# A change to a kernel

A Trainium2 kernel in Tile. Each change is traced through the code before it is run; then its result is given, and at the end why.

## The inputs

From the reference program:

~~~python
D_MODEL = 2048
BATCH = 1
SEQ = 256
DEPTH = 1
N_META = 16
Q_BLOCK = 128
HEAD_DIM = 128
FOX_HEADS = 6
FOX_W = FOX_HEADS * HEAD_DIM
DIFF_HEADS = 4
DIFF_QK = 64
DIFF_V = 128
DIFF_W = DIFF_HEADS * DIFF_V
CONV_CH = 768
CONV_WIDTH = 31
MIX_W = FOX_W + DIFF_W + CONV_CH
D_FF = 5632
FFN_CONV = 3
EPS = 1e-6
SUBLN_EPS = 1e-5
FOX_SCALE = HEAD_DIM ** -0.5
DIFF_SCALE = DIFF_QK ** -0.5
O_FQ = 0
O_FK = O_FQ + FOX_W
O_FV = O_FK + FOX_W
O_FF = O_FV + FOX_W
O_DQ = O_FF + FOX_HEADS
O_DK = O_DQ + DIFF_HEADS * 2 * DIFF_QK
O_DV = O_DK + DIFF_HEADS * 2 * DIFF_QK
O_CG = O_DV + DIFF_W
N_IN = O_CG + 2 * CONV_CH
CHUNK = 64
ROPE_THETA = 500000.0
NEG_INF = -1e30
N_BRANCHES = 2
MLA_HEADS = 8
MLA_NOPE = 128
MLA_ROPE = 64
MLA_V = 128
MLA_Q_RANK = 512
MLA_KV_RANK = 256
DSA_HEADS = 8
DSA_KV_HEADS = 2
DSA_GROUP = DSA_HEADS // DSA_KV_HEADS
DSA_HEAD_DIM = 128
DSA_ROT = DSA_HEAD_DIM // 4
IDX_HEADS = 16
IDX_DIM = 64
IDX_ROT = IDX_DIM // 4
DSA_TOPK_MAX = 256
PEER_HEADS = 8
def setup_inputs(seed=0):
    out = dict(first_inputs(seed))
    for name, value in second_inputs(seed + 1).items():
        if name != "x":
            out[name + "_2"] = value
    return out
def setup_inputs(seed=0):
    import zlib
    import numpy as np
    out = dict(_drawn_inputs(seed))
    spreads = {}
    factors = {'ln_b': 3.564,
     'norm_mix_g_2': 5.789,
     'mla_q_norm_g_2': 8.0,
     'mla_kv_norm_g_2': 8.0,
     'norm_ffn_g_2': 26.897,
     'norm_final_g_2': 31.453}
    for name, (base, spread) in spreads.items():
        noise = np.random.default_rng([zlib.crc32(name.encode()), seed]).standard_normal(out[name].shape)
        drawn = base * np.exp(spread * noise) if base else spread * noise
        out[name] = __import__('jax').numpy.asarray(drawn.astype(out[name].dtype))
    for name, factor in factors.items():
        out[name] = (out[name] * factor).astype(out[name].dtype)
    return out
~~~

## The kernel

This version passes the check below. Parts that the changes do not touch are left out, as marked.

~~~python
from collections import deque
import numpy as np
import concourse.bass as bass
import concourse.tile as tile
from concourse import mybir
F32 = mybir.dt.float32
F32R = mybir.dt.float32r
BF16 = mybir.dt.bfloat16
I32 = mybir.dt.int32
U32 = mybir.dt.uint32
AF = mybir.ActivationFunctionType
OP = mybir.AluOpType
AX = mybir.AxisListType
P = 128
D = 2048
NKT = D // P
# ... lines 17 to 19 left out
T = 256
NEG = -1e30
MARK = -3e38
EPS = 1e-6
SUBLN_EPS = 1e-5
FOX_H, DIFF_H, CONV_T, TAPS = 6, 4, 6, 31
FF_T = 44
MLA_H, DSA_H, IDX_H = 8, 8, 16
PEER_H, TOPK = 8, 16
NE_T = 128
# ... lines 30 to 32 left out
DSA_SCALE = P ** -0.5
# ... lines 34 to 37 left out
def _order(ms, ks, group):
    ms = list(ms)
    out = [(m, k) for k in ks for m in ms[:group]]
    for m in ms[group:]:
        out += [(m, k) for k in ks]
    return out
def _tiles_in1():
    t = []
    for step in "D0 a0 g0 a1 g1 a2 g2 f0 F0 a4 g4 D1 a3 g3 F1 a5 g5 D2 F2 D3 F3 F4 F5".split():
        i = int(step[1])
        if step[0] == "D":
# ... lines 49 to 57 left out
    + [("dk", i) for i in range(2)] + [("dv", i) for i in range(2)]
    + [("iq", i) for i in range(8)] + [("dq", i) for i in range(8)]
)
N2A = len(TILES_IN2)
TILES_IN2 = TILES_IN2 + [(g, m) for m in range(NKT) for g in ("g0", "g1")]
# ... lines 63 to 71 stand in the diff
    + [(("qr", 0), k) for k in range(4)]
    + [(("kn", 0), k) for k in range(2)] + [(("kn", 1), k) for k in range(2)]
)
def _order_br():
    out = []
# ... lines 77 to 82 left out
S_OUT2 = _order(range(NKT), range(NKT), 1)
S_PQ = _order(range(PEER_H), range(NKT), 4)
S_U = _order(range(NE_T), range(NKT), 1)
# ... lines 86 to 104 left out
for _n, _c in [("dw", TAPS * CONV_T), ("bdw", CONV_T), ("lng", CONV_T), ("lnb", CONV_T), ("fconv", 3 * FF_T),
# ... lines 106 to 109 left out
class Stream:
    RAHEAD = RAW_BUFS - 1
    SAHEAD = 3
    def __init__(self, nc, raw_pool, split_pool, plan):
        self.nc, self.rp, self.sp, self.plan = nc, raw_pool, split_pool, plan
        self.i = self.nd = self.ns = 0
        self.raw, self.parts = {}, {}
    def load(self):
        t = self.rp.tile([P, 8, P], F32, name="raw")
        self.nc.sync.dma_start(t.rearrange("p a b -> p (a b)"), self.plan[self.nd])
        self.raw[self.nd] = t
        self.nd += 1
    def _split(self):
        c, half = divmod(self.ns, 2)
        src = self.raw[c][:, 4 * half:4 * half + 4, :]
        hi = self.sp.tile([P, 4, P], F32R, name="whi")
        lo = self.sp.tile([P, 4, P], F32R, name="wlo")
        self.nc.scalar.copy(hi, src)
        self.nc.vector.tensor_tensor(out=lo, in0=src, in1=hi.bitcast(F32), op=OP.subtract)
# ... lines 129 to 132 left out
    def split_ahead(self, n):
        while self.ns <= n:
            self._split()
    def next(self):
        i = self.i
        self.i += 1
        while self.nd < len(self.plan) and self.nd <= i // 2 + self.RAHEAD:
            self.load()
        while self.ns < 2 * len(self.plan) and self.ns <= i + self.SAHEAD:
            self._split()
        return self.parts.pop(i)
class Lanes:
    def __init__(self):
        self.seq, self.par, self.rate, self.credit = {}, [], {}, {}
    def add(self, lane, gen, rate=1.0):
# ... lines 148 to 152 left out
    def _advance(self, lane):
        q = self.seq[lane]
        while q:
# ... lines 156 to 161 left out
    def pump_post(self):
        self.par = [g for g in self.par if next(g, self) is not self]
    def pump(self):
        self.pump_post()
        for lane in list(self.seq):
            self.credit[lane] = min(self.credit[lane] + self.rate[lane], self.rate[lane] + 1)
            while self.credit[lane] >= 1:
# ... lines 169 to 171 left out
    def drain(self, lane=None):
        for name in ([lane] if lane else list(self.seq)):
            while self._advance(name):
# ... lines 175 to 177 left out
    def drain_post(self):
        while self.par:
            self.pump_post()
def _run(g):
    for _ in g:
        pass
def _body(tc, A, out, tap=None, stop=None):
    nc = tc.nc
    V, S, G, PE = nc.vector, nc.scalar, nc.gpsimd, nc.tensor
    PSUM = bass.MemoryType.PSUM
    pools = []
    def open_pool(name, bufs=1, **kw):
        cm = tc.tile_pool(name=name, bufs=bufs, reuse_waits="tile", **kw)
        p = cm.__enter__()
        pools.append((p, cm))
        return p
    def close_pool(p):
        i = next(i for i, (q, _) in enumerate(pools) if q is p)
        pools.pop(i)[1].__exit__(None, None, None)
    base = open_pool("base")
    epst = base.tile([P, 2], F32, name="epst")
    ident = base.tile([P, P], F32, name="ident")
# ... lines 200 to 204 left out
    V.memset(epst[:, 0:1], EPS)
# ... lines 206 to 210 left out
    splitp = open_pool("split", bufs=4)
    bigx = open_pool("bigx")
    accp = open_pool("acc", bufs=4, space=PSUM)
    atp = open_pool("att", bufs=1, space=PSUM)
    ring = open_pool("ring", bufs=4, side="right")
    nrm = open_pool("nrm", bufs=2, side="right")
    g1p = open_pool("g1p", bufs=1, side="right")
    gv1 = g1p.tile([P, NGV_ALL - NGV], F32, name="gv1")
    def chunks(name):
        return [A[name][i] for i in range(A[name].shape[0])]
    plan = chunks("w_in1") + chunks("w_out1") + chunks("w_gu") + chunks("w_dn")
    ca, cm = chunks("w_in2a"), chunks("w_mla")
    plan += ca[:20] + chunks("w_uv") + cm[:4] + ca[20:40] + cm[4:] + ca[40:] + chunks("w_in2b") + chunks("w_br") + chunks("w_out2") + chunks("w_pq")
    plan += chunks("w_u")
    plan += [A["peer_v"][e * P:(e + 1) * P, c * 1024:(c + 1) * 1024] for e in range(NE_T) for c in range(2)]
    st = Stream(nc, rawp, splitp, plan)
    lanes = Lanes()
    def finish():
        while pools:
            close_pool(pools[-1][0])
    def mm3(ps, wh, wl, xh, xl, first, last):
        PE.matmul(ps, wh, xh, start=first, stop=False)
        PE.matmul(ps, wh, xl, start=False, stop=False)
        PE.matmul(ps, wl, xh, start=False, stop=last)
    def mmc(ps, wh, wl, xhl, first, last):
        if not last:
# ... lines 237 to 241 left out
    def gemm(slots, mm, done, pre=None, after=None):
        left = {}
        for m, _ in slots:
            left[m] = left.get(m, 0) + 1
        total = dict(left)
        live = {}
        for s0 in range(0, len(slots), 4):
            if pre is not None:
                pre(s0 // 4)
# ... lines 251 to 257 stand in the diff
                if last:
                    done(m, live.pop(m))
            lanes.pump()
    def evac_sum(pool, ps, dst, scale=1.0):
        t = pool.tile([P, T], F32, name="evt")
        S.activation(t, ps[:, T:2 * T], AF.Copy, scale=scale)
        V.scalar_tensor_tensor(out=dst, in0=ps[:, 0:T], scalar=scale, in1=t, op0=OP.mult, op1=OP.add)
    def warm_sqrt():
        S.activation(epst[:, 1:2], epst[:, 0:1], AF.Sqrt)
    def newton_steps(dst, ss, v, t, count, eps):
        V.tensor_scalar(v, ss, 1.0 / count, eps, OP.mult, OP.add)
        V.tensor_scalar(dst.bitcast(I32), v.bitcast(I32), -0.5, float(0x5F3759DF), OP.mult, OP.add)
        yield
        for _ in range(3):
            V.tensor_tensor(out=t, in0=dst, in1=dst, op=OP.mult)
            V.scalar_tensor_tensor(out=t, in0=t, scalar=-0.5, in1=v, op0=OP.mult, op1=OP.mult)
            V.scalar_tensor_tensor(out=dst, in0=t, scalar=1.5, in1=dst, op0=OP.add, op1=OP.mult)
            yield
    class SumSq:
        def __init__(self, pool, n, name, acc=None):
            self.pool, self.n = pool, n
            self.acc = acc if acc is not None else pool.tile([P, n], F32, name="ssacc" + name, tag="ssacc")
            self.first = True
            self.sq = deque()
        def square(self, src):
            if self.first:
                S.activation(self.acc, src, AF.Square)
# ... lines 285 to 288 left out
        def accumulate(self):
            if self.sq:
                G.tensor_tensor(out=self.acc, in0=self.acc, in1=self.sq.popleft(), op=OP.add)
# ... lines 292 to 294 left out
        def parts(self):
            p = [self.acc] + list(self.sq)
            self.sq.clear()
            return p
        def rstd(self, dst, count, tag="o"):
            parts = self.parts()
            ps = atp.tile([P, 512], F32, name=tag, bufs=2 if tag == "s" else 1)[:, 0:self.n]
            for i, t in enumerate(parts):
                PE.matmul(ps, ones, t, start=i == 0, stop=i == len(parts) - 1)
            std = nrm.tile([P, self.n], F32, name="std", bufs=1)
            S.activation(std, ps, AF.Sqrt, bias=epst[:, 0:1], scale=1.0 / count)
            V.reciprocal(dst, std)
        def rstd_rows(self, count, eps):
            w, g = {T: (128, 2), T1: (86, 3)}[self.n]
            parts = self.parts()
            ps = atp.tile([P, 512], F32, name="o")
            for j in range(g):
                for i, t in enumerate(parts):
# ... lines 313 to 315 left out
            yield from newton_steps(r, ps[0:w, 0:g], v, t, count, eps)
            self.dg = nrm.tile([P, T1], F32, name="rdg", bufs=1)[0:w, 0:self.n].rearrange("p (a b) -> p a b", a=g)
            V.tensor_tensor(out=self.dg, in0=ident[0:w, 0:w].unsqueeze(1).broadcast_to([w, g, w]),
                            in1=r.unsqueeze(2).broadcast_to([w, g, w]), op=OP.mult)
        def rstd_cols(self, dst):
            w, g = self.dg.shape[0], self.dg.shape[1]
            ps = atp.tile([P, 512], F32, name="o")
# ... lines 323 to 337 stand in the diff
    def split_lo(src, g, hi, lo):
        V.scalar_tensor_tensor(out=lo, in0=src, scalar=g, in1=hi.bitcast(F32), op0=OP.mult, op1=OP.subtract)
    def split_scaled(src, g, hi, lo):
        S.activation(hi, src, AF.Identity, scale=g)
        V.scalar_tensor_tensor(out=lo, in0=src, scalar=g, in1=hi.bitcast(F32), op0=OP.mult, op1=OP.subtract)
    def split(src, hi, lo):
        S.copy(hi, src)
        V.tensor_tensor(out=lo, in0=src, in1=hi.bitcast(F32), op=OP.subtract)
# ... lines 346 to 348 left out
    Y = bigx.tile([P, 2, NKT, T1], F32R, name="Y", tag="X")
# ... lines 350 to 352 left out
    for k0, k1, n in ((0, 2, 1), (2, 4, 1), (4, 8, 1), (8, 12, 0), (12, 16, 0)):
        nc.sync.dma_start(x0[:, k0:k1, :], A["x0T"][:, k0:k1, :])
        for _ in range(n):
# ... lines 356 to 375 left out
    def consts_a():
        for _ in range(4):
            yield
        S.dma_start(gv1, A["gv"][:, NGV:NGV_ALL])
        S.dma_start(ident, A["ident"])
# ... lines 381 to 385 left out
        for _ in range(4):
            yield
        V.tensor_copy(identb, ident)
        V.tensor_copy(maskA, mf)
        yield
        V.tensor_copy(selq, sf.unsqueeze(2).broadcast_to([70, FOX_H, T0]))
        V.tensor_scalar(selk, sf.unsqueeze(2).broadcast_to([70, FOX_H, 88]), -1.0, None, OP.mult)
# ... lines 393 to 395 left out
        V.tensor_tensor(out=t[:, 0, :], in0=lamv[:, 0, :], in1=lamv[:, 1, :], op=OP.mult)
        V.tensor_tensor(out=t[:, 1, :], in0=lamv[:, 2, :], in1=lamv[:, 3, :], op=OP.mult)
        V.tensor_reduce(small[:, 0:2], t, AX.X, OP.add)
        yield
        S.activation(small[:, 2:4], small[:, 0:2], AF.Exp)
        V.tensor_tensor(out=small[:, 4:5], in0=small[:, 3:4], in1=small[:, 2:3], op=OP.subtract)
# ... lines 402 to 404 left out
    U = {}
    cacc = {}
    conv_done = set()
    def conv_dve(i):
        acc, u = cacc[i], U[i]
        o = GV["dw"][0] - NGV + i * TAPS
        V.tensor_scalar(acc, u[:, TS:TS + T1], gv1[:, o:o + 1], gcol("bdw", i), OP.mult, OP.add)
        yield
        for k in range(1, TAPS):
            V.scalar_tensor_tensor(out=acc, in0=u[:, TS + k:TS + k + T1], scalar=gv1[:, o + k:o + k + 1], in1=acc,
# ... lines 415 to 418 left out
    def conv_pool(i):
        acc, u = cacc[i], U[i]
        o = GV["dw"][0] - NGV + i * TAPS
        S.activation(acc, u[:, TS:TS + T1], AF.Identity, scale=gv1[:, o:o + 1], bias=gcol("bdw", i))
        for k in range(1, TAPS):
            pr = wk.tile([P, T1], F32, name="pr", bufs=2)
            S.activation(pr, u[:, TS + k:TS + k + T1], AF.Identity, scale=gv1[:, o + k:o + k + 1])
            G.tensor_tensor(out=acc, in0=acc, in1=pr, op=OP.add)
# ... lines 427 to 429 left out
    def o_free():
        while held[0]:
            yield
    def conv_ln():
        while len(conv_done) < CONV_T:
# ... lines 435 to 441 left out
        G.tensor_tensor(out=s, in0=cacc[0], in1=cacc[1], op=OP.add)
        yield
        for i in range(2, CONV_T):
            G.tensor_tensor(out=s, in0=s, in1=cacc[i], op=OP.add)
            yield
        yield from o_free()
        ps = atp.tile([P, 512], F32, name="o")
        PE.matmul(ps[:, 0:T1], ones, s, start=True, stop=True)
        mean = tmp()
        S.activation(mean, ps[:, 0:T1], AF.Copy, scale=1.0 / 768)
        yield
        ss = SumSq(nrm, T1, "ln", tmp())
        for i in range(CONV_T):
            G.tensor_tensor(out=cacc[i], in0=cacc[i], in1=mean, op=OP.subtract)
# ... lines 456 to 459 left out
        yield from ss.rstd_rows(768, EPS)
# ... lines 461 to 521 left out
        V.tensor_tensor(out=dg, in0=ident[0:88, 0:88].unsqueeze(1).broadcast_to([88, 3, 88]),
                        in1=st_[0:88, 6:9].unsqueeze(2).broadcast_to([88, 3, 88]), op=OP.mult)
# ... lines 524 to 595 left out
        V.tensor_tensor(out=d2, in0=ident[0:88, 0:88].unsqueeze(1).broadcast_to([88, 3, 88]),
                        in1=st2[0:88, 3:6].unsqueeze(2).broadcast_to([88, 3, 88]), op=OP.mult)
# ... lines 598 to 623 left out
        V.tensor_tensor(out=dg, in0=ident[0:88, 0:88].unsqueeze(1).broadcast_to([88, 3, 88]),
                        in1=st_[0:88, 3:6].unsqueeze(2).broadcast_to([88, 3, 88]), op=OP.mult)
# ... lines 626 to 637 left out
        V.tensor_tensor(out=z, in0=ps[0:FOX_H, 0:T0], in1=rstd1[0:FOX_H, :], op=OP.mult)
# ... lines 639 to 642 left out
        S.activation(a, a, AF.Exp, scale=-1.0)
        S.activation(a, a, AF.Ln, bias=1.0)
        yield
        V.tensor_scalar(z, z, 0.0, None, OP.min)
        V.tensor_tensor(out=z, in0=z, in1=a, op=OP.subtract)
# ... lines 648 to 657 left out
    def done_in1(m, ps):
# ... lines 659 to 664 left out
        elif kind == "gt":
# ... lines 666 to 669 left out
            def rest(t=t, u=u, i=i):
                S.activation(t, t, AF.Tanh, scale=0.5)
                G.memset(u[:, 0:30], 0.0)
# ... lines 673 to 693 left out
        elif kind == "dk":
# ... lines 695 to 698 left out
            G.memset(ta[64:128, :], 0.0)
            G.memset(tb[0:64, :], 0.0)
# ... lines 701 to 709 left out
    def pre_in1(s):
# ... lines 711 to 717 left out
        if s == NKT - 2:
            ss1.rstd(rstd1, D)
    gemm(S_IN1, lambda m, ps, wh, wl, k, f, l: mm3(ps[:, 0:T0], wh, wl, hn[:, 0, k, :], hn[:, 1, k, :], f, l),
# ... lines 721 to 729 left out
    def mm_out1(m, ps, wh, wl, k, f, l):
        while k not in ready:
            lanes.pump()
        mm3(ps[:, 0:T1], wh, wl, Y[:, 0, k, :], Y[:, 1, k, :], f, l)
    def done_out1(m, ps):
        if m == NKT - 2:
            warm_sqrt()
# ... lines 737 to 740 left out
    gemm(S_OUT1, mm_out1, done_out1)
# ... lines 742 to 747 left out
    rm = nrm.tile([P, T1], F32, name="rstd")
    ssm.rstd(rm, D)
    hres = open_pool("hres", bufs=1, side="right")
    h1 = hres.tile([P, NKT, T1], F32, name="h1")
    hn2 = bigx.tile([P, NKT, 2, T1], F32R, name="hn2", tag="X")
    ssh = SumSq(nrm, T1, "h")
    rstd2 = nrm.tile([P, T1], F32, name="rstd")
    def h1_add(k):
        V.scalar_tensor_tensor(out=m1[:, k, :], in0=m1[:, k, :], scalar=gcol("post_mix", k), in1=rm, op0=OP.mult, op1=OP.mult)
        (V if k < 2 else G).tensor_tensor(out=h1[:, k, :], in0=x0[:, k, TS:T0], in1=m1[:, k, :], op=OP.add)
    def h1_hi(k):
        split_hi(h1[:, k, :], gcol("pre_ffn", k), hn2[:, k, 0, :])
        ssh.square(h1[:, k, :])
    def h1_lo(k):
# ... lines 762 to 764 left out
    def ffn_pools():
# ... lines 766 to 771 left out
        F["a"] = F["act"].tile([P, FF_T, 2, T], F32R, name="act")
    def mm_gu(m, ps, wh, wl, k, f, l):
# ... lines 774 to 777 left out
    def gate_done(i, ps):
        w = F["w"]
        g = w.tile([P, T1], F32, name="g", bufs=3)
        V.tensor_tensor(out=g, in0=ps[:, 0:T1], in1=rstd2, op=OP.mult)
# ... lines 782 to 784 left out
        S.activation(c, g[:, 0:T], AF.Identity, scale=gv1[:, o:o + 1])
        V.scalar_tensor_tensor(out=c, in0=g[:, 1:1 + T], scalar=gv1[:, o + 1:o + 2], in1=c, op0=OP.mult, op1=OP.add)
        V.scalar_tensor_tensor(out=c, in0=g[:, 2:2 + T], scalar=gv1[:, o + 2:o + 3], in1=c, op0=OP.mult, op1=OP.add)
        yield
        S.activation(c, c, AF.Silu)
        G.tensor_tensor(out=c, in0=c, in1=rstd2[:, T1 - T:T1], op=OP.mult)
        F["s", i] = c
# ... lines 792 to 798 stand in the diff
            yield
        V.tensor_tensor(out=u, in0=u, in1=F.pop(("s", i)), op=OP.mult)
        yield
        split(u, F["a"][:, i, 0, :], F["a"][:, i, 1, :])
        F["r", i] = True
    def post_now(gen):
        if next(gen, lanes) is not lanes:
            lanes.post(gen)
# ... lines 807 to 813 stand in the diff
    C1 = 6.28125
    C2 = float(np.float32(2 * np.pi - C1))
    C3 = float(2 * np.pi - C1 - C2)
    MAGIC = 12582912.0
    PI_IN = float(np.nextafter(np.float32(np.pi), np.float32(0)))
    def tables():
# ... lines 820 to 826 left out
        for _ in range(4):
# ... lines 828 to 832 left out
        for j, kind in enumerate(("mla", "dsa", "idx")):
# ... lines 834 to 837 left out
            V.tensor_scalar(n, n, MAGIC, None, OP.subtract)
# ... lines 839 to 846 left out
            S.activation(sn, r, AF.Sin, scale=gcol("sign", j))
            S.activation(r, r, AF.Abs)
            S.activation(co, r, AF.Sin, scale=-1.0, bias=half_pi)
# ... lines 850 to 855 left out
    def mm_dn(m, ps, wh, wl, k, f, l):
        while ("r", k) not in F:
            lanes.pump_post()
        mmc(ps, wh, wl, F["a"][:, k, :, :], f, l)
    def done_dn(m, ps):
        nonlocal m2
        if m == NKT - 2:
            warm_sqrt()
        if m2 is None:
            m2 = bigx.tile([P, NKT, T], F32, name="m2", tag="X")
# ... lines 866 to 869 left out
    gemm(S_DN, mm_dn, done_dn)
# ... lines 871 to 876 left out
    rm2 = nrm.tile([P, T], F32, name="rstd")
    ssm2.rstd(rm2, D)
    stB = open_pool("stB")
    wb = None
    x2d = [tc.dram_tile([P, T], F32, name=f"x2d{k}") for k in range(NKT)]
    xhl = stB.tile([P, NKT, 2, T], F32R, name="xhl2", tag="xhl")
    ssx = SumSq(nrm, T, "x2")
    rstdx = nrm.tile([P, T], F32, name="rstd")
    def x2_add(k):
        res = h1[:, k, T1 - T:T1]
        V.scalar_tensor_tensor(out=m2[:, k, :], in0=m2[:, k, :], scalar=gcol("post_ffn", k), in1=rm2, op0=OP.mult, op1=OP.mult)
        (V if k < 2 else G).tensor_tensor(out=res, in0=res, in1=m2[:, k, :], op=OP.add)
    def x2_hi(k):
        res = h1[:, k, T1 - T:T1]
        split_hi(res, gcol("mix2", k), xhl[:, k, 0, :])
        ssx.square(res)
    def x2_lo(k):
# ... lines 894 to 900 stand in the diff
        nonlocal wb
        close_pool(hres)
        close_pool(g1p)
        wb = open_pool("wkB", bufs=2)
    def rope(q, kind, r0, r1):
        while kind not in tabs:
# ... lines 907 to 909 left out
        for b in range(r0, r1, 64):
            G.tensor_tensor(out=t[b:b + 32, :], in0=q[b + 32:b + 64, :], in1=sn[b + 32:b + 64, :], op=OP.mult)
            G.tensor_tensor(out=t[b + 32:b + 64, :], in0=q[b:b + 32, :], in1=sn[b:b + 32, :], op=OP.mult)
            yield
        G.tensor_tensor(out=q[r0:r1, :], in0=q[r0:r1, :], in1=co[r0:r1, :], op=OP.mult)
        G.tensor_tensor(out=q[r0:r1, :], in0=q[r0:r1, :], in1=t[r0:r1, :], op=OP.add)
        yield
    B = {}
    def evac_norm(ps, dst, scale=1.0):
        t = wb.tile([P, T], F32, name="evt")
        S.copy(t, ps[:, T:2 * T])
        V.tensor_tensor(out=dst, in0=ps[:, 0:T], in1=t, op=OP.add)
        yield
        V.scalar_tensor_tensor(out=dst, in0=dst, scalar=scale, in1=rstdx, op0=OP.mult, op1=OP.mult)
# ... lines 924 to 927 left out
    def lat_done(i, ps):
        yield from evac_norm(ps, cq[:, i, :])
        grp = "q" if i < 4 else "kv"
        if grp not in ssq:
            ssq[grp] = SumSq(nrm, T, grp)
# ... lines 933 to 938 stand in the diff
            yield from ssq[grp].rstd_rows(512 if i == 3 else 256, EPS)
            yield
            yield
            ssq[grp].rstd_cols(r)
# ... lines 943 to 948 left out
            B["lat", grp] = True
    def padded_pair(src, name, r0):
        a = stB.tile([P, T], F32, name=name + "A")
        b = stB.tile([P, T], F32, name=name + "B")
# ... lines 953 to 956 left out
        B[name] = (a, b)
# ... lines 958 to 967 left out
    def iw_done(ps):
# ... lines 969 to 971 left out
        tp = atp.tile([P, 512], F32, name="pt")
        for tt in range(2):
            PE.transpose(tp[:, tt * P:(tt + 1) * P], t[:, tt * P:(tt + 1) * P], ident)
        S.copy(iwT, tp[:, 0:2 * P].rearrange("p (a b) -> p a b", a=2)[:, :, 0:IDX_H])
        yield
    def dv_done(i, ps):
# ... lines 978 to 980 left out
        while "pt" in B:
            yield
        tp = atp.tile([P, 512], F32, name="pt")
        for kt in range(2):
            PE.transpose(tp[:, kt * P:(kt + 1) * P], t[:, kt * P:(kt + 1) * P], ident)
        S.copy(dvT[:, i].rearrange("p a b -> p (a b)"), tp[:, 0:2 * P])
        yield
    def rot_done(kind, i, ps):
        name, table, rows, scale = {"dk": ("dk", "dsa", 64, 1.0), "dq": ("dq", "dsa", 64, DSA_SCALE),
                                    "iq": ("iq", "idx", 128, 64 ** -0.5)}[kind]
        t = stB.tile([P, T], F32, name=f"{name}{i}")
        yield from evac_norm(ps, t, scale)
        yield from rope(t, table, 0, rows)
        B[kind, i] = t
        yield
    gd = [tc.dram_tile([P, 2, T], F32, name=f"gd{m}") for m in range(NKT)]
    def gate2_done(g, m, ps):
        if g == 0:
            B["g", m] = wb.tile([P, 2, T], F32, name="gt2", bufs=3)
        gt = B["g", m]
# ... lines 1001 to 1003 left out
        V.tensor_tensor(out=gt, in0=ps[:, 0:T], in1=t, op=OP.add)
        yield
        G.tensor_tensor(out=gt, in0=gt, in1=rstdx, op=OP.mult)
        yield
        S.activation(gt, gt, AF.Tanh, scale=0.5)
        yield
        if g == 1:
            S.dma_start(gd[m], B.pop(("g", m)))
    def done_in2(m, ps):
        once("rstdx", in2_pools)
# ... lines 1014 to 1023 stand in the diff
            post_now(iw_done(ps))
        elif kind == "dv":
            post_now(dv_done(i, ps))
        elif kind in ("dk", "dq", "iq"):
# ... lines 1028 to 1035 left out
    def need(*keys):
        while any(k not in B for k in keys):
            yield
    def index_scores(tt):
        n = P * (tt + 1)
        yield from need("ik", *[("iq", j) for j in range(8)])
        acc = wb.tile([P, T], F32, name="isc", bufs=2)[:, 0:n]
        def prod(j):
            ps = atp.tile([P, 512], F32, name="s", bufs=2)
            for a in range(2):
                PE.matmul(ps[:, a * T:a * T + n], B["iq", j][:, tt * P:(tt + 1) * P], B["ik"][a][:, 0:n], start=True, stop=True)
# ... lines 1047 to 1049 left out
        for j in range(8):
# ... lines 1051 to 1055 left out
            for a in range(2):
                w = iwT[:, tt, 2 * j + a:2 * j + a + 1]
                if j == 0 and a == 0:
                    V.tensor_scalar(acc, rl[:, a, 0:n], w, None, OP.mult)
                else:
                    V.scalar_tensor_tensor(out=acc, in0=rl[:, a, 0:n], scalar=w, in1=acc, op0=OP.mult, op1=OP.add)
            yield
        o = 0 if tt == 0 else P
        V.tensor_tensor(out=acc, in0=acc, in1=maskB[:, o:o + n], op=OP.add)
        m8 = wb.tile([P, 8], F32, name="m8", bufs=2)
        for r in range(8):
            V.max(m8, acc)
            V.match_replace(acc, m8, acc, MARK)
            yield
        V.tensor_scalar(selB[:, o:o + n], acc, MARK, NEG, OP.not_equal, OP.mult)
        B["sel", tt] = True
    OH = {}
    def head2(kind, h):
        if kind == "mla":
            yield from need(("mlaq", h), ("mlar", h // 2), "vA", "kpe")
            q, k = B["mlaq", h], B["mlak", h]
            qr, kp = B["mlar", h // 2], B["kpe"][h % 2]
            v = [B["vA"][:, kt, h * P:(h + 1) * P] for kt in range(2)]
            mask, slot = maskB, h
        else:
            yield from need(("dq", h), ("dk", h // 4), ("sel", 1))
            q, k = B["dq", h], B["dk", h // 4]
            v = [dvT[:, h // 4, kt, :] for kt in range(2)]
            mask, slot = selB, 8 + h
        if "o" not in OH:
            OH["o"] = bigx.tile([P, 16, 2, T], F32R, name="ohl", tag="X")
        ps = atp.tile([P, 512], F32, name="s", bufs=2)
        sc = []
        for tt in range(2):
# ... lines 1090 to 1104 left out
        V.reciprocal(st_[:, 4:6], st_[:, 2:4])
        for tt in range(2):
# ... lines 1107 to 1109 left out
        tp = atp.tile([P, 512], F32, name="pt")
        for j in range(3):
            PE.transpose(tp[:, j * P:(j + 1) * P], p[:, j * P:(j + 1) * P], ident)
        B["pt"] = True
        yield
        del B["pt"]
        pt = wb.tile([P, 384], F32, name="pt2", bufs=2)
        S.copy(pt, tp[:, 0:384])
        yield
        o = atp.tile([P, 512], F32, name="o")
        PE.matmul(o[:, 0:T], v[0], pt[:, 0:T], start=True, stop=False)
        PE.matmul(o[:, P:T], v[1], pt[:, T:384], start=False, stop=True)
        yield
        split(o[:, 0:T], OH["o"][:, slot, 0, :], OH["o"][:, slot, 1, :])
        B["out", slot] = True
# ... lines 1125 to 1131 stand in the diff
        for k in range(2):
            for n in range(2):
                while ("lat", "kv") not in B:
                    lanes.pump_post()
                hi, lo = st.next()
# ... lines 1137 to 1149 left out
        B["vA"] = vA
    mla_v()
    def mla_pair(p):
        def mm(m, ps, wh, wl, k, f, l):
            while ("lat", "q") not in B:
                lanes.pump_post()
            mmc(ps, wh, wl, chl[:, k if m[0][0] == "q" else 4 + k, :, :], f, l)
        def done(m, ps):
# ... lines 1158 to 1161 left out
            if kind == "qn":
                evac_sum(wb, ps, t, MLA_SCALE)
                B["mlaq0", h] = t
            elif kind == "kn":
                evac_sum(wb, ps, t)
                B["mlak", h] = t
                B["mlaq", h] = B["mlaq0", h]
# ... lines 1169 to 1171 left out
                lanes.post(rope_q(t))
        def rope_q(t):
            yield from rope(t, "mla", 0, 128)
            B["mlar", p] = t
            yield
        gemm(S_MLA, mm, done)
    mla_pair(0)
    mla_pair(1)
    gemm(S_IN2A[10 * NKT:20 * NKT], mm_in2, done_in2)
    for p in (2, 3):
        while ("out", 2 * p - 3) not in B:
            lanes.pump()
        mla_pair(p)
    gemm(S_IN2A[20 * NKT:], mm_in2, done_in2)
    for h in range(DSA_H):
        lanes.add("attn", head2("dsa", h))
    gemm(S_IN2B, mm_in2, done_in2)
# ... lines 1189 to 1191 left out
    def mm_br(m, ps, wh, wl, k, f, l):
        slot = (8 if m[0] == "b" else 0) + k
        while ("out", slot) not in B:
            lanes.pump()
        mmc(ps, wh, wl, OH["o"][:, slot, :, :], f, l)
    def merge(m, ps):
# ... lines 1198 to 1202 left out
        V.scalar_tensor_tensor(out=t, in0=g[:, 0, :], scalar=1.0, in1=t, op0=OP.add, op1=OP.mult)
        V.scalar_tensor_tensor(out=b, in0=g[:, 1, :], scalar=1.0, in1=b, op0=OP.add, op1=OP.mult)
        V.tensor_tensor(out=t, in0=t, in1=b, op=OP.add)
        yield
        S.activation(mhl[:, m, 0, :], t, AF.Copy, scale=0.5)
        V.scalar_tensor_tensor(out=mhl[:, m, 1, :], in0=t, scalar=0.5, in1=mhl[:, m, 0, :].bitcast(F32),
                               op0=OP.mult, op1=OP.subtract)
        B["mg", m] = True
# ... lines 1211 to 1213 left out
    def done_br(m, ps):
        nonlocal mhl
        if mhl is None:
# ... lines 1217 to 1225 left out
    gemm(S_BR, mm_br, done_br)
# ... lines 1227 to 1231 left out
    x3d = [tc.dram_tile([P, T], F32, name=f"x3d{k}") for k in range(NKT)]
    x3hl = None
    ss3 = SumSq(nrm, T, "x3")
    def mm_out2(m, ps, wh, wl, k, f, l):
        while ("mg", k) not in B:
            lanes.pump_post()
        mmc(ps, wh, wl, mhl[:, k, :, :], f, l)
    def x3_done(m, ps):
        nonlocal x3hl
        if x3hl is None:
            x3hl = bigx.tile([P, NKT, 2, T], F32R, name="x3hl", tag="X")
        for j in (range(0, 3) if m == 0 else range(m + 2, min(m + 3, NKT))):
            B["res", j] = ring.tile([P, T], F32, name="res")
            nc.sync.dma_start(B["res", j], x2d[j])
        res = B.pop(("res", m))
        t = wb.tile([P, T], F32, name="bra", bufs=2)
        evac_sum(wb, ps, t)
        yield
        G.tensor_tensor(out=res, in0=res, in1=t, op=OP.add)
        yield
# ... lines 1252 to 1258 stand in the diff
    lanes.drain_post()
    if stop == "x3":
        return finish()
    lanes.drain()
# ... lines 1263 to 1266 left out
    tk = open_pool("tk", bufs=1)
# ... lines 1268 to 1272 left out
    subk = tk.tile([P, 2 * PEER_H, P], F32, name="subk")
# ... lines 1274 to 1276 left out
    tv = tk.tile([P, 2, PEER_H, 2, TOPK], F32, name="tv")
    ti = tk.tile([P, 2, PEER_H, 2, TOPK], U32, name="ti")
    tsc = tk.tile([P, 2, PEER_H, TOPK], F32, name="tsc")
    tpo = tk.tile([P, 2, PEER_H, TOPK], U32, name="tpo")
    K = {}
# ... lines 1282 to 1289 left out
    def peer_head(h, q):
        ps = atp.tile([P, 512], F32, name="s", bufs=2)
        for tt in range(2):
# ... lines 1293 to 1296 left out
        sc = tk.tile([P, 4, P], F32, name="psc", bufs=2)
        S.copy(sc.rearrange("p a b -> p (a b)"), ps)
        yield
        for tt in range(2):
            for p_ in range(2):
                yield from top16(tv[:, tt, h, p_, :], ti[:, tt, h, p_, :], sc[:, 2 * tt + p_, :])
            cand = tk.tile([P, TOPK, TOPK], F32, name="cand", bufs=2)
            V.tensor_tensor(out=cand, in0=tv[:, tt, h, 0, :].unsqueeze(2).broadcast_to([P, TOPK, TOPK]),
                            in1=tv[:, tt, h, 1, :].unsqueeze(1).broadcast_to([P, TOPK, TOPK]), op=OP.add)
            yield
# ... lines 1307 to 1313 stand in the diff
            pf = tk.tile([P, 2, PEER_H, TOPK], F32, name="pf")
            pu = tk.tile([P, 2, PEER_H, TOPK], U32, name="pu")
            V.tensor_scalar(pu[:, 0], tpo[:, tt], 4, None, OP.logical_shift_right)
# ... lines 1317 to 1323 stand in the diff
                    e = tk.tile([P, HH, TOPK, TOPK], F32, name="eq")
                    ef = e.rearrange("p a b c -> p (a b) c")
                    V.tensor_tensor(out=ef, in0=pf[:, p_, hs].rearrange("p a b -> p (a b)").unsqueeze(2).broadcast_to([P, HH * TOPK, TOPK]),
                                    in1=iota[:, 0:TOPK].unsqueeze(1).broadcast_to([P, HH * TOPK, TOPK]), op=OP.is_equal)
                    yield
                    yield
                    V.tensor_tensor(out=e, in0=e, in1=tif[:, hs, p_, :].unsqueeze(2).broadcast_to([P, HH, TOPK, TOPK]), op=OP.mult)
                    yield
                    yield
# ... lines 1333 to 1351 stand in the diff
            S.copy(ghi[:, c], tp[:, 2 * P:3 * P])
            V.tensor_tensor(out=glo[:, c], in0=tp[:, 2 * P:3 * P], in1=ghi[:, c].bitcast(F32), op=OP.subtract)
            yield
        close_pool(tk)
        K["gp"] = open_pool("gp")
        K["G"] = K["gp"].tile([P, NE_T, T], F32, name="G")
    def gate_matrix():
        Gm = K["G"]
        gh = ghi.bitcast(F32)
        def onehots(t):
            o2 = pe.tile([P, P], F32R, name="o2", bufs=4)
            mv = pe.tile([P, 2, P], F32R, name="mv", bufs=3)
            G.tensor_scalar(o2, iota, TI[:, 1, t:t + 1], None, OP.is_equal)
            (V if t % 4 == 0 else G).tensor_scalar(mv[:, 0, :], iota, TI[:, 0, t:t + 1], gh[:, t:t + 1], OP.is_equal, OP.mult)
# ... lines 1366 to 1368 left out
        for t in range(T + 3):
# ... lines 1370 to 1372 left out
            if 0 <= u < T:
                if u % 2 == 0:
                    ps[u] = atp.tile([P, 512], F32, name="s", bufs=2)
# ... lines 1376 to 1382 left out
    def collect(Gm, ps, t):
        V.tensor_reduce(Gm[:, :, t:t + 2].rearrange("p e t -> p t e"), ps.rearrange("p (t h e) -> p t e h", t=2, h=2), AX.X, OP.add)
    def pq_done(h, ps):
        once("rstd3", peer_pools)
        q = tk.tile([P, T], F32, name="pq", bufs=PEER_H)
        t = pe.tile([P, T], F32, name="evt")
        S.copy(t, ps[:, T:2 * T])
        V.tensor_tensor(out=t, in0=ps[:, 0:T], in1=t, op=OP.add)
        V.tensor_tensor(out=q, in0=t, in1=rstd3, op=OP.mult)
        lanes.add("peer", peer_head(h, q))
        if h == PEER_H - 1:
# ... lines 1394 to 1398 left out
    def pre_pq(s):
        if s == 6:
            ss3.rstd(rstd3, D)
    mm_x3 = lambda m, ps, wh, wl, k, f, l: mmc(ps, wh, wl, x3hl[:, k, :, :], f, l)
    gemm(S_PQ, mm_x3, pq_done, pre_pq)
    def a_done(e, ps):
# ... lines 1405 to 1407 left out
        V.tensor_tensor(out=z, in0=ps[:, 0:T], in1=t, op=OP.add)
        yield
        G.tensor_tensor(out=z, in0=z, in1=rstd3, op=OP.mult)
# ... lines 1411 to 1418 left out
    def coef(e):
        c = C.pop(("a", e))
        V.tensor_tensor(out=c, in0=c, in1=K["G"][:, e, :], op=OP.mult)
# ... lines 1422 to 1431 left out
    gemm(S_U, mm_x3, lambda e, ps: post_now(a_done(e, ps)), pre_u)
    lanes.drain_post()
    Gm = K["G"]
    if tap:
        tap("G", Gm)
    close_pool(atp)
    close_pool(accp)
    vps = open_pool("vps", space=PSUM)
    acc = [[vps.tile([P, 512], F32, name=f"y{tt}{n}") for n in range(4)] for tt in range(2)]
    xg = bigx.tile([P, NKT + 8, T], F32, name="xg", tag="X")
    def vmm(e, n, tt, hi, lo):
        c = C[e]
        ps = acc[tt][n]
        ch, cl = (c[:, j, tt * P:(tt + 1) * P] for j in range(2))
        hi, lo = hi.rearrange("p a b -> p (a b)"), lo.rearrange("p a b -> p (a b)")
        PE.matmul(ps, ch, hi, start=e == 0, stop=False)
        PE.matmul(ps, cl, hi, start=False, stop=False)
        PE.matmul(ps, ch, lo, start=False, stop=e == NE_T - 1)
    for e in range(NE_T):
        if e + 2 < NE_T:
            load_a(e + 2)
        if e < NKT:
            S.dma_start(xg[:, e, :], x3d[e])
        elif e == NKT:
            S.dma_start(xg[:, NKT:NKT + 8, :].rearrange("p a b -> p (a b)"), A["gfin"])
        elif NKT < e <= 2 * NKT:
            dk = e - NKT - 1
            for tt in range(2):
                PE.matmul(acc[tt][dk // 4][:, (dk % 4) * P:(dk % 4 + 1) * P], xg[:, dk, tt * P:(tt + 1) * P], ident, start=False, stop=False)
# ... lines 1461 to 1467 left out
        else:
            parts = [st.next() for _ in range(4)]
            for tt in range(2):
                for n in range(4):
                    vmm(e, n, tt, *parts[n])
# ... lines 1473 to 1488 stand in the diff
    m = np.zeros((P, 564), np.float32)
    for i, (q0, nq) in enumerate(QT):
        nk = KT1[i][0] + KT1[i][1]
        mo = [0, 102, 292][i]
# ... lines 1493 to 1500 left out
    for tt in range(2):
# ... lines 1502 to 1504 left out
    c["iota"] = np.ascontiguousarray(np.broadcast_to(np.arange(P, dtype=np.float32)[None], (P, P)))
    return c
def _chunked(w, slots, index=None):
    kt, mt = w.shape[0] // P, w.shape[1] // P
    b = w.reshape(kt, P, mt, P)
    ks = np.array([k for _, k in slots])
    ms = np.array([m if index is None else index[m] for m, _ in slots])
# ... lines 1512 to 1519 left out
def _arrays(inputs):
# ... lines 1521 to 1538 left out
    put("fconv", I["w_ffn_conv"][0].reshape(3, FF_T, P).transpose(2, 1, 0).reshape(P, 3 * FF_T))
# ... lines 1540 to 1548 left out
    for j, (rot, width) in enumerate([(64, 64), (32, 128), (16, 64)]):
# ... lines 1550 to 1557 left out
    a["pos"] = np.ascontiguousarray(np.broadcast_to(I["positions_2"].reshape(1, T), (P, T)))
    a["lamv"] = np.ascontiguousarray(np.broadcast_to(
# ... lines 1560 to 1562 left out
    cols = np.zeros((D, len(TILES_IN1) * P), np.float32)
    for t, (kind, i) in enumerate(TILES_IN1):
# ... lines 1565 to 1568 left out
    gu = np.empty((D, FF_T, 2, P), np.float32)
    gu[:, :, 0, :] = I["w_gate"][0].reshape(D, FF_T, P)
    gu[:, :, 1, :] = I["w_up"][0].reshape(D, FF_T, P)
    a["w_gu"] = _chunked(gu.reshape(D, 2 * FF_T * P), S_GU)
# ... lines 1573 to 1576 left out
    cols = np.zeros((D, len(TILES_IN2) * P), np.float32)
    for t, (kind, i) in enumerate(TILES_IN2):
        if kind in ("g0", "g1"):
            idx = o2["g"] + int(kind[1]) * D + i * P + np.arange(P)
# ... lines 1581 to 1591 left out
    a["w_in2a"] = _chunked(cols, S_IN2A)
    a["w_in2b"] = _chunked(cols, S_IN2B)
# ... lines 1594 to 1606 left out
    a["w_uv"] = np.ascontiguousarray(I["mla_w_uv_2"][0].reshape(2, P, 1024))
# ... lines 1608 to 1610 left out
    a["w_br"] = _chunked(br, S_BR, bidx)
    a["w_out2"] = _chunked(I["w_out_2"][0], S_OUT2)
    a["w_pq"] = _chunked(I["peer_w_q_2"][0].reshape(D, PEER_H * P), S_PQ)
    u = I["peer_u_2"][0].reshape(NE_T, P, 2, 8, P)
    a["w_u"] = np.ascontiguousarray(u.transpose(0, 2, 4, 3, 1)).reshape(2 * NE_T, P, 1024)
    sk = np.zeros((2, 64, PEER_H, 2, P), np.float32)
# ... lines 1617 to 1635 left out
~~~

## The check

Each version is built for the chip and then run in the instruction-level simulator with its race detector on. The run must end, and the outputs must be finite and agree with the reference within bounds. A version can fail by a data race, a semaphore race, a deadlock, NaN or inf, wrong values, a read of memory that it has not written, or a refusal by the build. The simulator fills memory that was never written with NaN and refuses most reads of bytes that still belong to an earlier tile. Tile gives a tile its slot at its first write; tiles of one tag take their slots in the order in which the code first writes them, while other ready work may be reordered; a deadlock over slots is found when the kernel is built.

## Change 1, to the kernel above

~~~diff
--- before.py
+++ after.py
@@ -63,9 +63,9 @@
 YORDER = list(range(6, 10)) + list(range(0, 5)) + list(range(10, 16)) + [5]
 S_IN1 = _order(range(len(TILES_IN1)), range(NKT), 4)
 S_OUT1 = _order(range(NKT), YORDER, 4)
-S_GU = _order(range(2 * FF_T), range(NKT), 4)
+S_GU = _order(range(2 * FF_T), range(NKT), 6)
 S_DN = _order(range(NKT), range(FF_T), 1)
-S_IN2A = _order(range(N2A), range(NKT), 4)
+S_IN2A = _order(range(N2A), range(NKT), 6)
 S_IN2B = _order(range(N2A, len(TILES_IN2)), range(NKT), 1)
 S_MLA = (
     [(("qn", 0), k) for k in range(4)] + [(("qn", 1), k) for k in range(4)]
@@ -251,7 +251,7 @@
             hi, lo = st.next()
             for j, (m, k) in enumerate(slots[s0:s0 + 4]):
                 if m not in live:
-                    live[m] = accp.tile([P, 512], F32, name="acc")
+                    live[m] = accp.tile([P, 512], F32, name="acc") if len(live) < 4 else atp.tile([P, 512], F32, name="s", bufs=2)
                 first, last = left[m] == total[m], left[m] == 1
                 left[m] -= 1
                 mm(m, live[m], hi[:, j, :], lo[:, j, :], k, first, last)
@@ -323,15 +323,17 @@
             for j in range(g):
                 PE.matmul(ps[:, j * w:(j + 1) * w], ones[0:w, :], self.dg[:, j, :], start=True, stop=True)
             S.copy(dst, ps[:, 0:self.n])
-    def skewed(n, *stages, last=None):
-        most = max(ahead for _, ahead in stages)
+    def skewed(n, group, *stages, last=None):
+        at = -max(ahead for _, ahead in stages) - 1
         def pre(s):
-            for v in (range(-most, 1) if s == 0 else (s,)):
+            nonlocal at
+            while at < (4 * s + 3) // group:
+                at += 1
                 for f, ahead in stages:
-                    if 0 <= v + ahead < n:
-                        f(v + ahead)
-            if s == n - 2 and last is not None:
-                last()
+                    if 0 <= at + ahead < n:
+                        f(at + ahead)
+                if at == n - 2 and last is not None:
+                    last()
         return pre
     def split_hi(src, g, hi):
         S.activation(hi, src, AF.Identity, scale=g)
@@ -792,7 +794,7 @@
         yield
     def up_done(i, ps):
         w = F["w"]
-        u = w.tile([P, T], F32, name="u", bufs=2)
+        u = w.tile([P, T], F32, name="u", bufs=3)
         evac_sum(w, ps, u)
         yield
         while ("s", i) not in F:
@@ -807,7 +809,7 @@
     def done_gu(m, ps):
         once("rstd2", ffn_pools)
         post_now(gate_done(m // 2, ps) if m % 2 == 0 else up_done(m // 2, ps))
-    gemm(S_GU, mm_gu, done_gu, skewed(NKT, (h1_add, 5), (h1_hi, 4), (h1_lo, 3),
+    gemm(S_GU, mm_gu, done_gu, skewed(NKT, 6, (h1_add, 5), (h1_hi, 4), (h1_lo, 3),
                                       last=lambda: ssh.rstd(rstd2, D)))
     tabs = {}
     INV2PI = float(np.float32(1.0 / (2 * np.pi)))
@@ -894,7 +896,7 @@
         res = h1[:, k, T1 - T:T1]
         split_lo(res, gcol("mix2", k), xhl[:, k, 0, :], xhl[:, k, 1, :])
         ssx.accumulate()
-        nc.sync.dma_start(x2d[k], res)
+        S.dma_start(x2d[k], res)
         if tap:
             tap(f"x2_{k}", res)
     def in2_pools():
@@ -933,6 +935,8 @@
         ssq[grp].add(cq[:, i, :])
         yield
         if i in (3, 5):
+            while i == 5 and ("lat", "q") not in B:
+                yield
             r = wb.tile([P, T], F32, name="latr", bufs=1)
             yield
             yield
@@ -1014,10 +1018,10 @@
         kind, i = TILES_IN2[m]
         if kind == "cq":
             post_now(lat_done(i, ps))
-            if i == 3:
-                ssx.rstd(rstdx, D)
         elif kind == "ckv":
             post_now(lat_done(4 + i, ps))
+            if i == 1:
+                ssx.rstd(rstdx, D)
         elif kind == "kr":
             post_now(kr_done(ps))
         elif kind == "iw":
@@ -1125,7 +1129,7 @@
     def mm_in2(m, ps, wh, wl, k, f, l):
         mmc(ps, wh, wl, xhl[:, k, :, :], f, l)
     gemm(S_IN2A[:10 * NKT], mm_in2, done_in2,
-         skewed(NKT, (x2_add, 5), (x2_hi, 4), (x2_lo, 3)))
+         skewed(NKT, 6, (x2_add, 5), (x2_hi, 4), (x2_lo, 3)))
     def mla_v():
         vA = stB.tile([P, 2, MLA_H * P], F32, name="vA")
         pss = {(tt, n): accp.tile([P, 512], F32, name="acc") for n in range(2) for tt in range(2)}
@@ -1252,7 +1256,7 @@
         split_scaled(res, gcol("ffn2", m), x3hl[:, m, 0, :], x3hl[:, m, 1, :])
         B["x3", m] = True
         ss3.add(res)
-        nc.sync.dma_start(x3d[m], res)
+        S.dma_start(x3d[m], res)
         if tap:
             tap(f"x3_{m}", res)
     gemm(S_OUT2, mm_out2, lambda m, ps: post_now(x3_done(m, ps)))
@@ -1307,7 +1311,20 @@
             yield from top16(tsc[:, tt, h, :], tpo[:, tt, h, :], cand.rearrange("p a b -> p (a b)"))
     def peer_slots():
         HH = PEER_H // 2
-        NS = PEER_H * TOPK
+        g = tk.tile([P, 2, PEER_H, TOPK], F32, name="g")
+        gf, tf = g.rearrange("p a b c -> p (a b) c"), tsc.rearrange("p a b c -> p (a b) c")
+        V.tensor_tensor(out=gf, in0=tf, in1=tf[:, :, 0:1].broadcast_to([P, 2 * PEER_H, TOPK]), op=OP.subtract)
+        yield
+        yield
+        S.activation(g, g, AF.Exp)
+        yield
+        yield
+        r = tk.tile([P, 2 * PEER_H], F32, name="gr")
+        V.tensor_reduce(r, gf, AX.X, OP.add)
+        V.reciprocal(r, r)
+        yield
+        V.tensor_tensor(out=gf, in0=gf, in1=r.unsqueeze(2).broadcast_to([P, 2 * PEER_H, TOPK]), op=OP.mult)
+        yield
         for tt in range(2):
             tif = tk.tile([P, PEER_H, 2, TOPK], F32, name="tif")
             V.tensor_copy(tif, ti[:, tt])
@@ -1317,7 +1334,7 @@
             V.tensor_scalar(pu[:, 1], tpo[:, tt], 15, None, OP.bitwise_and)
             V.tensor_copy(pf, pu)
             yield
-            sl = tk.tile([P, 3, PEER_H, TOPK], F32, name="sl")
+            sl = tk.tile([P, 2, PEER_H, TOPK], F32, name="sl")
             for p_ in range(2):
                 for hf in range(2):
                     hs = slice(hf * HH, (hf + 1) * HH)
@@ -1333,19 +1350,9 @@
                     V.tensor_reduce(sl[:, p_, hs].rearrange("p a b -> p (a b)"), ef, AX.X, OP.add)
                     yield
                     yield
-            g = sl[:, 2]
-            V.tensor_tensor(out=g, in0=tsc[:, tt], in1=tsc[:, tt, :, 0:1].broadcast_to([P, PEER_H, TOPK]), op=OP.subtract)
-            yield
-            S.activation(g, g, AF.Exp)
-            yield
-            r = tk.tile([P, PEER_H], F32, name="gr")
-            V.tensor_reduce(r, g, AX.X, OP.add)
-            V.reciprocal(r, r)
-            V.tensor_tensor(out=g, in0=g, in1=r.unsqueeze(2).broadcast_to([P, PEER_H, TOPK]), op=OP.mult)
-            yield
             tp = atp.tile([P, 512], F32, name="pt")
-            for j in range(3):
-                PE.transpose(tp[:, j * P:(j + 1) * P], sl[:, j].rearrange("p a b -> p (a b)"), ident)
+            for j, t in enumerate((sl[:, 0], sl[:, 1], g[:, tt])):
+                PE.transpose(tp[:, j * P:(j + 1) * P], t.rearrange("p a b -> p (a b)"), ident)
             yield
             c = slice(tt * P, (tt + 1) * P)
             S.copy(TI[:, :, c], tp[:, 0:2 * P].rearrange("p (a b) -> p a b", a=2))
@@ -1473,16 +1480,28 @@
         C.pop(e)
     gf = xg[:, NKT:NKT + 8, :].rearrange("p a b -> p (a b)")
     fs = pe.tile([P, 2, 8], F32, name="fs", bufs=1)
-    for tt in range(2):
+    warm_sqrt()
+    def stats(tt):
         for n in range(4):
             sq = pe.tile([P, 512], F32, name="fsq", tag="evt")
             S.activation(sq, acc[tt][n], AF.Square, accum_out=fs[:, tt, n:n + 1])
         V.tensor_reduce(fs[:, tt, 4:5], fs[:, tt, 0:4], AX.X, OP.add)
-        _run(newton_steps(fs[:, tt, 6:7], fs[:, tt, 4:5], fs[:, tt, 5:6], fs[:, tt, 7:8], D, EPS))
-        for n in range(4):
-            o = splitp.tile([P, 512], F32, name="fo", tag=("whi", "wlo")[n % 2])
-            V.scalar_tensor_tensor(out=o, in0=acc[tt][n], scalar=fs[:, tt, 6:7], in1=gf[:, n * 512:(n + 1) * 512], op0=OP.mult, op1=OP.mult)
-            nc.sync.dma_start(out[tt * P:(tt + 1) * P, n * 512:(n + 1) * 512], o)
+        S.activation(fs[:, tt, 5:6], fs[:, tt, 4:5], AF.Sqrt, scale=1.0 / D, bias=epst[:, 0:1])
+        V.reciprocal(fs[:, tt, 6:7], fs[:, tt, 5:6])
+    def result(tt, n):
+        o = splitp.tile([P, 512], F32, name="fo", tag=("whi", "wlo")[n % 2])
+        g = gf[:, n * 512:(n + 1) * 512]
+        if n < 3:
+            V.scalar_tensor_tensor(out=o, in0=acc[tt][n], scalar=fs[:, tt, 6:7], in1=g, op0=OP.mult, op1=OP.mult)
+        else:
+            S.activation(o, acc[tt][n], AF.Identity, scale=fs[:, tt, 6:7])
+            G.tensor_tensor(out=o, in0=o, in1=g, op=OP.mult)
+        nc.sync.dma_start(out[tt * P:(tt + 1) * P, n * 512:(n + 1) * 512], o)
+    stats(0)
+    result(0, 0)
+    stats(1)
+    for tt, n in ((0, 3), (0, 1), (1, 3), (0, 2), (1, 0), (1, 1), (1, 2)):
+        result(tt, n)
     return finish()
 def _const_arrays():
     c = {"ident": np.eye(P, dtype=np.float32)}
~~~

### Trace

1. The diff, hunk by hunk.
- `S_GU` and `S_IN2A` change from group 4 to group 6, which also changes the chunk order of `w_gu` and `w_in2a`.
- `gemm` takes live accumulators 5 and 6 from `atp` tag `"s"` (2 banks).
- `skewed` gains `group` and a running counter `at`.
- `up_done` tile `u` goes from 2 to 3 buffers.
- Both `skewed` calls pass 6.
- The stores of `x2d` and `x3d` move to the ScalarE queue.
- `lat_done` for i == 5 waits for `("lat", "q")`.
- `ssx.rstd(rstdx, D)` moves from cq 3 to ckv 1.
- `peer_slots` computes the softmax `g` once for both halves, and `sl` shrinks to 2 planes.
- The tail uses a Sqrt activation and splits the result work among engines.

2. Order and weight chunks. `_order(range(88), range(16), 6)` emits 96 slots, k outer and m inner, then 16 slots per further m. The total is 88 * 16, unchanged. `_chunked(..., S_GU)` and `_chunked(cols, S_IN2A)` take the same lists, so host layout and kernel agree. `S_IN2A[:10 * NKT]` holds 160 slots: 96 for the group of six, then four tiles. That is 20 chunks of 8 slots, which `ca[:20]` matches.

3. PSUM banks. `accp` has 4; `atp` has `s` x2, `o` and `pt`; the sum is 8. In the first group, m0 to m3 meet `len(live)` 0 to 3 and take `acc`, while m4 and m5 take `s`. Six different banks are held, so one group's `start` cannot clear another's bits. Later tiles come one at a time with `live` empty and take `acc`. Do other users of `s` collide? `ssh.rstd` and `ssx.rstd` use the default tag `"o"`. `head2` and `index_scores` need keys in `B` that the first group has not produced. This closes for the printed users.

4. `skewed`. With stages 5, 4 and 3, `at` starts at -6. At s = 0 the bound is 3 // 6 = 0, so v runs -5 to 0, as the old range did. Middle trip s = 10: slots 40 to 43 have k = 6 and 7, the bound is 43 // 6 = 7, and `h1_lo` has been called up to k = 10. For the end, `at` = 14 is reached at s = 21 (87 // 6 = 14). `h1_lo(15)` ran at `at` = 12, so `last` sees every square. It fires once, because `at` only grows.

5. GU, rstd2. The first `done_gu` comes at slot 90, in quad s = 22. `ssh.rstd(rstd2, D)` was issued at s = 21. `gate_done` reads `rstd2` in its first segment, after that write. This closes by `if at == n - 2 and last is not None`. The buffer count of `c` stands in a left-out line. `u` has three slots for ups 0, 1 and 2, which finish together.

6. IN2A, rstdx. This call passes no `last`. The only printed write is `ssx.rstd(rstdx, D)` under `elif kind == "ckv"` with `if i == 1`. The readers in IN2A are in `evac_norm`: `S.copy`, `V.tensor_tensor`, `yield`, then `V.scalar_tensor_tensor(out=dst, in0=dst, scalar=scale, in1=rstdx, ...)`. Is the write issued before the second segment of the first finished tile?

7. The quads by hand. For k = 15, slots 90 to 95 are m0 to m5. Quad s = 22 has slots 88 to 91: (m4, k14), (m5, k14), (m0, k15), (m1, k15). Quad s = 23 has slots 92 to 95: m2, m3, m4, m5 at k15. 96 is a multiple of 4, but the final row of six straddles two quads.
In quad 22, `done(m0)` calls `post_now(lat_done(0, ps))`. The first segment issues the copy and the add, yields, and the generator is posted. `done(m1)` does the same. The loop over j then ends and `lanes.pump()` runs, whose first statement is `self.pump_post()`. That calls `next` on each posted generator, so cq 0 proceeds past the yield and issues the multiply with `in1=rstdx`. Only in quad 23, at slot 95, does `done(m5)` reach ckv 1 and issue `ssx.rstd(rstdx, D)`.

8. Could the tile order save it? The head of `TILES_IN2` is left out. If ckv 1 were m0 or m1, the write would fall in quad 22 before the pump. The passing version constrains this: with group 4 its row k15 filled one quad (slots 60 to 63), and the write came at cq 3. It had to be within those four tiles, otherwise the same pump would have read `rstdx` too early. With cq tiles taken in ascending index, the first four are cq 0 to 3, so ckv 1 is no earlier than m5. The seam is also visible in the edit: the write was moved to the last tile of the new group, which suits an aligned quad only. The body of `post` is left out, but the generator's consumer `pump_post` is printed and has no delay.

9. Does anything else write `rstdx`? It is `nrm.tile([P, T], F32, name="rstd")`, with no memset. `once("rstdx", in2_pools)` calls `in2_pools`, whose printed lines close `hres` and `g1p` and open `wkB`. No dependency can point from the read to a write traced later, so the later write only becomes a write after that read. The read therefore touches a tile with no first write: no valid slot data, either unwritten or left by an earlier `rstd` tile.

10. The remaining places, briefly. The `i == 5` wait: lat 3 is an independent posted generator and can set `("lat", "q")` while 5 yields; no cycle is printed. DRAM stores on ScalarE: the trace follows `x2d[k]` and `x3d[m]` as tiles, and both reads stay after their stores in code. `peer_slots`: `g` is [P, 2, 8, 16]; `tf[:, :, 0:1]` broadcasts to [P, 16, 16]; each `g[:, tt]` flattens to 128 columns for the transpose, with `tp` columns 256 to 383 still read for `ghi`. Tail: `G.tensor_tensor` reads `o` and `g`, both in SBUF, so GpSimd touches no PSUM; `S.activation` may read PSUM. `fs[:, tt, 5:6]` is written before the reciprocal reads it. `warm_sqrt` reads `epst[:, 0:1]`, set at the start.

11. Weighing. One fault stands, and it is fixed by trace order rather than timing: cq 0 and cq 1 are scaled by `rstdx` one quad before its first write. A NaN in the output or wrong values would be consequences that come later than the refused read. The forecast is a read of memory that was never written or still belongs to an earlier tile. The remaining doubt is in the left-out head of `TILES_IN2` and in `post`.

Verdict before the run: it reads memory that it has not written, or goes out of bounds (chance of passing: 7 in 100).

### Result

The version read memory that it had not written, or went out of bounds.

~~~text
RuntimeError: Attempt to read data for sbuf tensor rstd_14287 (id: 2448) accessed memory that's potentially conflicting with
  - rstd_5647 (line 756, 
~~~

## Trying a fix

Steps 7 and 9 found this fault. The message's rstd_14287 is `rstdx`, read before its first write; line 756 belongs to rstd_5647, which is `rstd2`, the same-tag tile two allocations earlier with `nrm` at two buffers. The message is cut after that line.

~~~diff
--- before.py
+++ after.py
@@ -1021,6 +1021,4 @@
         elif kind == "ckv":
             post_now(lat_done(4 + i, ps))
-            if i == 1:
-                ssx.rstd(rstdx, D)
         elif kind == "kr":
             post_now(kr_done(ps))
@@ -1130,5 +1128,6 @@
         mmc(ps, wh, wl, xhl[:, k, :, :], f, l)
     gemm(S_IN2A[:10 * NKT], mm_in2, done_in2,
-         skewed(NKT, 6, (x2_add, 5), (x2_hi, 4), (x2_lo, 3)))
+         skewed(NKT, 6, (x2_add, 5), (x2_hi, 4), (x2_lo, 3),
+                last=lambda: ssx.rstd(rstdx, D)))
     def mla_v():
         vA = stB.tile([P, 2, MLA_H * P], F32, name="vA")
~~~

`last` fires at quad 21, after `x2_lo(15)` at `at` 12 and before the first finished tile in quad 22, so every `rstdx` read follows its write. The sum takes the single `atp` bank of tag `o`, with no printed holder there. The group of six and the softmax and tail edits stay. Left-out buffer counts and a fault that this one hid in later, unrun code are the main risks. Chance of passing: 85 in 100.

The patched version passed the check.

The run confirms the cure: the `rstdx` write, issued from `last` at quad 21, precedes the pump that follows the first finished tiles. It was not run on a chip. The patch orders each multiply after the write whose value it needs, and gives up only the later placement at `ckv` 1. Calling `ssx.rstd` in `in2_pools`, which `once` runs ahead of the first `post_now`, is another place; it was not run, and the body of `once` is left out. No run tested the other hunks alone, so none is proven singly.

## Why change 1 failed

The deciding rule is in the check's text and the code: a tile gets its slot at its first write, and the simulator refuses most reads of bytes that still belong to an earlier tile, this one included. In straight-line code whose order Tile keeps, as here, a write traced after a read cannot supply that read. Before the change, row k15 of a group of four filled the quad of slots 60 to 63, so the write at `cq` 3 preceded the pump that resumed the posted generators. A chip would be harmed: the early multiply would scale by stale bytes (not run).

The trace in hindsight. The forecast was right, and by the right cause. Step 7 decided it with the quad boundary between slots 91 and 92. Recounted, these hold: 160 slots make 20 chunks, slots 40 to 43 touch k6 and k7, and `at` reaches 14 at s = 21. Step 8 rested on the left-out head of `TILES_IN2` and on the left-out body of `post`. The message bears out an early read. The patched version issues the write at quad 21, ahead of any finished tile, so its pass does not test the order assumed in step 8. Step 9 left open whether the bytes were unwritten or an earlier tile's; the message settles the latter. Step 5 is wrong that ups 0, 1 and 2 finish together: up 0 finishes at slot 91 in quad 22, and ups 1 and 2 at slots 93 and 95 in quad 23. Nothing in the verdict rests on it.

To carry over. When the group size changes in a loop that pumps posted generators every four slots, find which tiles finish before each pump, and check that a shared factor's write is issued before the first segment that reads it.
